# A change to a kernel

A Trainium2 kernel in Tile. Each change is traced through the code before it is run; then its result is given, and at the end why.

## The inputs

From the reference program:

~~~python
D_MODEL = 2048
BATCH = 1
SEQ = 512
DEPTH = 2
MIX = D_MODEL
D_MLA = MIX // 2
D_CONV = MIX - D_MLA
N_HEADS = 8
NOPE_DIM = 128
ROPE_DIM = 64
V_DIM = D_MLA // N_HEADS
QK_DIM = NOPE_DIM + ROPE_DIM
Q_LORA = 512
KV_LORA = 256
ROPE_THETA = 10000.0
Q_BLOCK = 128
CONV_K = 31
IN_COLS = Q_LORA + KV_LORA + ROPE_DIM + D_MLA + 2 * D_CONV + D_CONV
EPS = 1e-6
kernel_name = "hybrid_mla_conformer_conv_headgroups"
_drawn_inputs = setup_inputs
def setup_inputs(seed: int = 0) -> dict:
    key = jax.random.key(seed)
    ks = jax.random.split(key, 24)
    f32 = jnp.float32
    def w(k, shape, fan_in):
        return jax.random.normal(k, shape, f32) * (fan_in ** -0.5)
    def gain(k, shape):
        return 1.0 + 0.05 * jax.random.normal(k, shape, f32)
    def small(k, shape):
        return 0.02 * jax.random.normal(k, shape, f32)
    x = jax.random.normal(ks[0], (BATCH, SEQ, D_MODEL), f32)
    c = jax.random.normal(ks[1], (BATCH, D_MODEL), f32)
    offsets = jax.random.randint(ks[2], (BATCH, 1), 0, 1024, dtype=jnp.int32)
    positions = offsets + jnp.arange(SEQ, dtype=jnp.int32)[None, :]
    return {
        'x': x,
        'c': c,
        'positions': positions,
        'ada_w': w(ks[3], (DEPTH, D_MODEL, 3 * D_MODEL), D_MODEL),
        'ada_b': small(ks[4], (DEPTH, 3 * D_MODEL)),
        'norm_g': gain(ks[5], (DEPTH, D_MODEL)),
        'w_in': w(ks[6], (DEPTH, D_MODEL, IN_COLS), D_MODEL),
        'q_lat_g': gain(ks[7], (DEPTH, Q_LORA)),
        'w_q_up': w(ks[8], (DEPTH, Q_LORA, N_HEADS * QK_DIM), Q_LORA),
        'kv_lat_g': gain(ks[9], (DEPTH, KV_LORA)),
        'w_kv_up': w(ks[10], (DEPTH, KV_LORA, N_HEADS * (NOPE_DIM + V_DIM)), KV_LORA),
        'q_norm_g': gain(ks[11], (DEPTH, QK_DIM)),
        'k_norm_g': gain(ks[12], (DEPTH, QK_DIM)),
        'glu_b': small(ks[13], (DEPTH, 2 * D_CONV)),
        'dw_w': w(ks[14], (DEPTH, CONV_K, D_CONV), CONV_K),
        'dw_b': small(ks[15], (DEPTH, D_CONV)),
        'conv_ln_g': gain(ks[16], (DEPTH, D_CONV)),
        'conv_ln_b': small(ks[17], (DEPTH, D_CONV)),
        'w_pw': w(ks[18], (DEPTH, D_CONV, D_CONV), D_CONV),
        'b_pw': small(ks[19], (DEPTH, D_CONV)),
        'w_out': w(ks[20], (DEPTH, MIX, D_MODEL), MIX),
    }
def setup_inputs(seed=0):
    import zlib
    import numpy as np
    out = dict(_drawn_inputs(seed))
    spreads = {}
    factors = {'ada_b': 3.003,
     'q_lat_g': 8.0,
     'kv_lat_g': 4.418,
     'q_norm_g': 8.0,
     'k_norm_g': 8.0,
     'glu_b': 8.0,
     'dw_b': 6.359,
     'conv_ln_g': 3.281,
     'conv_ln_b': 8.0,
     'b_pw': 6.014}
    for name, (base, spread) in spreads.items():
        noise = np.random.default_rng([zlib.crc32(name.encode()), seed]).standard_normal(out[name].shape)
        drawn = base * np.exp(spread * noise) if base else spread * noise
        out[name] = __import__('jax').numpy.asarray(drawn.astype(out[name].dtype))
    for name, factor in factors.items():
        out[name] = (out[name] * factor).astype(out[name].dtype)
    return out
~~~

## The kernel

This version passes the check below.

~~~python
import math
from contextlib import ExitStack
import concourse.bass as bass
import concourse.tile as tile
from concourse import mybir
from concourse.masks import make_identity
from concourse._compat import with_exitstack
F32 = mybir.dt.float32
F32R = mybir.dt.float32r
I32 = mybir.dt.int32
AF = mybir.ActivationFunctionType
ALU = mybir.AluOpType
AX = mybir.AxisListType
P = 128
S = 512
D = 2048
KC = D // P
NT = S // P
DEPTH = 2
H = 8
DC = 1024
NCC = DC // P
CK = 31
EPS = 1e-6
QKD = 192
SCALE = 1.0 / math.sqrt(QKD)
MASKV = -(2.0 ** 100)
TWO_PI = 2.0 * math.pi
C1 = 6.28125
C2 = float.fromhex("0x1.fb4p-10")
C3 = TWO_PI - C1 - C2
MAGIC = 12582912.0
RSCALE = -27.0 / 1024.0
VOFF = {}
_o = 0
NA = 64
for _n, _w in (("ada_b", 48), ("norm_g", 16), ("qlg", 4), ("kvlg", 2), ("qng", 1), ("kng", 1), ("krg", 1),
               ("krs", 1), ("qrg", 1), ("qrs", 1),
               ("glu_v", 8), ("glu_g", 8), ("dw_b", 8), ("lng", 8), ("lnb", 8), ("bpw", 8), ("dw", 8 * CK)):
    VOFF[_n] = _o
    _o += _w
NV = _o
@with_exitstack
def hybrid_trunk(ctx, tc, xT, c, pos, invf, vec, adaT, w_s, w_t, w_kr, w_q, w_kv, w_pw, w_o, outT):
    nc = tc.nc
    V, A, T = nc.vector, nc.scalar, nc.tensor
    cp = ctx.enter_context(tc.tile_pool(name="cp", bufs=1))
    lp = ctx.enter_context(tc.tile_pool(name="lp", bufs=2))
    wp = ctx.enter_context(tc.tile_pool(name="wp", bufs=2))
    big = ctx.enter_context(tc.tile_pool(name="big", bufs=22))
    mid = ctx.enter_context(tc.tile_pool(name="mid", bufs=1))
    pp = ctx.enter_context(tc.tile_pool(name="pp", bufs=2, space=bass.MemoryType.PSUM))
    dp = ctx.enter_context(tc.tile_pool(name="dp", bufs=1, space=bass.MemoryType.DRAM))
    x1d = dp.tile([KC, P, S], F32, tag="x1d", name="x1d")
    kfd = dp.tile([DEPTH * H, P, NT], F32, tag="kfd", name="kfd")
    cd = dp.tile([NCC // 2, P, 2, S], F32, tag="cd", name="cd")
    uid = [0]
    def nm(s):
        uid[0] += 1
        return f"{s}_{uid[0]}"
    def r4(n):
        return big.tile([P, 2, S], F32R, tag="r4", name=nm(n))
    def r4f(n):
        return big.tile([P, 2, S], F32, tag="r4", name=nm(n))
    def f2(n, tag="t", bufs=2, pool=None):
        if tag == "t":
            return tmp[0].tile([P, S], F32, tag=tag, bufs=tmp[1], name=nm(n))
        return (pool or mid).tile([P, S], F32, tag=tag, bufs=bufs, name=nm(n))
    tmp = [None, 0]
    def use_tmp(pool, bufs):
        tmp[0], tmp[1] = pool, bufs
    NM, NU = 13, 2
    WENG = SENG = nc.gpsimd
    AENG = V
    PENG = (nc.gpsimd, V)
    F0 = (3.25, 2, 2, 1, 0)
    F1 = (3.5, 2.75, 2.25, 1.75, 0)
    VBUD = 1.5
    GL = 2
    K1, KH = 3, 8
    EARLY, NI, MR0, MR = 1, 1, 0.6, 0.7
    GB, GC = 2, (0.8, 0.6, 13)
    ALL = ((0, 8), (8, 8))
    NB = {'mm': 2, 'up': 2, 's': 2, 'pz': 1, 'cv': 1}
    def psum(tag, n):
        return pp.tile([P, S], F32, tag=tag, bufs=NB[tag], name=nm(n))
    WT = ['mm', 'up', 'up']
    wtn = [0]
    def wpsum(n):
        wtn[0] += 1
        return psum(WT[wtn[0] % len(WT)], n)
    def f(ap):
        return ap.bitcast(F32)
    def ms(n):
        return f2(n, "m", NM)
    phase = ExitStack()
    sp = phase.enter_context(tc.tile_pool(name="sp", bufs=1))
    use_tmp(sp, 3)
    ident = cp.tile([P, P], F32, tag="ident", name="ident")
    make_identity(nc, ident)
    ones = cp.tile([P, P], F32, tag="ones", name="ones")
    V.memset(ones, 1.0)
    identr = cp.tile([P, P], F32R, tag="identr", name="identr")
    A.copy(out=identr, in_=ident)
    maskf = f2("maskf")[:, 0:P]
    V.memset(maskf, 0.0)
    nc.gpsimd.affine_select(out=maskf, in_=maskf, compare_op=ALU.is_ge, fill=MASKV, base=0,
                            pattern=[[-1, P]], channel_multiplier=1)
    maskr = cp.tile([P, P], F32R, tag="maskr", name="maskr")
    A.copy(out=maskr, in_=maskf)
    halves = cp.tile([P, 2], F32, tag="halves", name="halves")
    V.memset(halves, 0.0)
    V.memset(halves[0:64, 0:1], 1.0)
    V.memset(halves[64:128, 1:2], 1.0)
    cosT = cp.tile([P, S], F32, tag="cosT", name="cosT")
    sinT = cp.tile([P, S], F32, tag="sinT", name="sinT")
    def rope_tables():
        posi = sp.tile([P, S], I32, tag="t", bufs=3, name="posi")
        nc.sync.dma_start(out=posi, in_=pos.partition_broadcast(P))
        iv = cp.tile([P, 1], F32, tag="iv", name="iv")
        nc.sync.dma_start(out=iv, in_=invf)
        ang, rd = f2("ang"), f2("rd")
        V.tensor_copy(out=ang, in_=posi)
        V.tensor_scalar(out=ang, in0=ang, scalar1=iv, scalar2=None, op0=ALU.mult)
        V.tensor_scalar(out=rd, in0=ang, scalar1=1.0 / TWO_PI, scalar2=MAGIC, op0=ALU.mult, op1=ALU.add)
        V.tensor_scalar(out=rd, in0=rd, scalar1=MAGIC, scalar2=None, op0=ALU.subtract)
        for cc in (C1, C2, C3):
            V.scalar_tensor_tensor(out=ang, in0=rd, scalar=-cc, in1=ang, op0=ALU.mult, op1=ALU.add)
        V.tensor_scalar(out=ang, in0=ang, scalar1=3.1415925, scalar2=-3.1415925, op0=ALU.min, op1=ALU.max)
        A.activation(out=sinT, in_=ang, func=AF.Sin)
        for p0 in (0, 64):
            V.tensor_scalar(out=sinT[p0:p0 + 32], in0=sinT[p0:p0 + 32], scalar1=-1.0, scalar2=None, op0=ALU.mult)
        V.tensor_scalar(out=rd, in0=ang, scalar1=-1.0, scalar2=None, op0=ALU.mult)
        V.tensor_max(out=rd, in0=rd, in1=ang)
        V.tensor_scalar(out=rd, in0=rd, scalar1=-1.0, scalar2=math.pi / 2, op0=ALU.mult, op1=ALU.add)
        A.activation(out=cosT, in_=rd, func=AF.Sin)
    def rsqrt_small(x, y, t, scaled=True):
        V.tensor_scalar(out=y.bitcast(I32), in0=x.bitcast(I32), scalar1=-0.5, scalar2=1597463007.0,
                        op0=ALU.mult, op1=ALU.add)
        V.tensor_mul(out=t, in0=y, in1=x)
        V.tensor_mul(out=t, in0=t, in1=y)
        V.scalar_tensor_tensor(out=t, in0=t, scalar=-10.0 / 3.0, in1=t, op0=ALU.add, op1=ALU.mult)
        V.scalar_tensor_tensor(out=y, in0=t, scalar=5.0, in1=y, op0=ALU.add, op1=ALU.mult)
        V.tensor_mul(out=t, in0=y, in1=x)
        V.tensor_mul(out=t, in0=t, in1=y)
        V.scalar_tensor_tensor(out=y, in0=t, scalar=-64.0 / 3.0, in1=y, op0=ALU.add, op1=ALU.mult)
        if scaled:
            V.tensor_scalar(out=y, in0=y, scalar1=RSCALE, scalar2=None, op0=ALU.mult)
    def token_sums(sq, rhs=None):
        ps, nt = psum("pz", "st"), sq.shape[1] // P
        rhs = ones[0:sq.shape[0], 0:1] if rhs is None else rhs
        w = rhs.shape[1]
        for i in range(nt):
            T.matmul(out=ps[:, i * w:(i + 1) * w], lhsT=sq[:, i * P:(i + 1) * P], rhs=rhs, start=True, stop=True)
        return ps[:, 0:nt] if w == 1 else ps[:, 0:nt * w].rearrange("p (i w) -> p i w", w=w)
    bc_ins = [None, None]
    def token_bc(v, scale=1.0):
        nt = v.shape[1]
        dg = f2("dg")[:, 0:nt * P]
        dgv = dg.rearrange("p (i d) -> p i d", i=nt)
        bc_ins[0] = V.scalar_tensor_tensor(
            out=dgv, in0=ident.unsqueeze(1).to_broadcast([P, nt, P]), scalar=scale,
            in1=v.unsqueeze(2).to_broadcast([P, nt, P]), op0=ALU.mult, op1=ALU.mult)
        pb = psum("pz", "stb")[:, 0:nt * P]
        for i in range(nt):
            T.matmul(out=pb[:, i * P:(i + 1) * P], lhsT=ones, rhs=dgv[:, i], start=True, stop=True)
        return pb
    def token_rsqrt_bc(sqsum, n, out):
        sm = lp.tile([P, 3, sqsum.shape[1] // P], F32, tag="sm", name=nm("sm"))
        V.tensor_scalar(out=sm[:, 0], in0=token_sums(sqsum), scalar1=1.0 / n, scalar2=EPS, op0=ALU.mult, op1=ALU.add)
        rsqrt_small(sm[:, 0], sm[:, 1], sm[:, 2], False)
        pb = token_bc(sm[:, 1], RSCALE)
        A.copy(out=out, in_=pb)
        return pb
    def load_w(src, a, b):
        raw = wp.tile([P, 1024], F32, tag="raw", bufs=3, name=nm("raw"))
        rawv = raw[:, :a * b].rearrange("p (a b) -> p a b", a=a)
        nc.sync.dma_start(out=rawv, in_=src)
        return rawv
    def split_w(rawv, eng, pool=None):
        a, b = rawv.shape[1:]
        hi = wp.tile([P, 512], F32R, tag="hi", bufs=4, name=nm("hi"))
        lo = (pool or wp).tile([P, 512], F32R, tag="lo", bufs=1 if pool else 3, name=nm("lo"))
        hiv = hi[:, :a * b].rearrange("p (a b) -> p a b", a=a)
        lov = lo[:, :a * b].rearrange("p (a b) -> p a b", a=a)
        A.copy(out=hiv, in_=rawv)
        i = eng.tensor_tensor(out=lov, in0=rawv, in1=f(hiv), op=ALU.subtract)
        if eng is nc.gpsimd:
            tc.keep_in_program_order(i)
        return hiv, lov
    def mm3(ps, whi, wlo, mhi, mlo, start, stop):
        T.matmul(out=ps, lhsT=whi, rhs=mhi, start=start, stop=False)
        T.matmul(out=ps, lhsT=whi, rhs=mlo, start=False, stop=False)
        T.matmul(out=ps, lhsT=wlo, rhs=mhi, start=False, stop=stop)
    def wtile(ps, src, mov, spans, eng):
        for k0, nk in spans:
            raw = load_w(src[:, k0:k0 + nk, :], nk, P)
            for q in range(0, nk, 4):
                hi, lo = split_w(raw[:, q:q + 4], eng)
                for k in range(k0 + q, k0 + q + 4):
                    mm3(ps, hi[:, k - k0 - q], lo[:, k - k0 - q], mov[k][:, 0], mov[k][:, 1],
                        k == spans[0][0], k == sum(spans[-1]) - 1)
                yield
    bgq = []
    extra = [None]
    def bg(budget):
        while bgq and budget > 0:
            cost, fn = bgq.pop(0)
            fn()
            budget -= cost
    avec, lvec, mods = [], [None], []
    for l in range(DEPTH):
        t = lp.tile([P, NA], F32, tag="avec", name=nm("avec"))
        nc.sync.dma_start(out=t, in_=vec[l, :, 0:NA])
        avec.append(t)
        mods.append(lp.tile([P, 48], F32, tag="mod", name=nm("mod")))
    def vv(l, n, j=0, w=1):
        o = VOFF[n] + j
        return avec[l][:, o:o + w] if o < NA else lvec[0][:, o - NA:o - NA + w]
    class Gemv:
        def __init__(self, pool, bufs):
            self.pool, self.bufs = pool, bufs
            self.cb = pool.tile([P, D], F32, tag="cb", bufs=1, name=nm("cb"))
            row = pool.tile([P, D], F32, tag="ada", bufs=bufs, name=nm("crow"))[0:1]
            nc.sync.dma_start(out=row, in_=c.unsqueeze(0))
            for n in range(D // S):
                z = psum("s", "cb")
                T.matmul(out=z, lhsT=ones[0:1, :], rhs=row[:, n * S:(n + 1) * S], start=True, stop=True)
                A.activation(out=self.cb[:, n * S:(n + 1) * S], in_=z, func=AF.Silu)
        def block(self, l, b):
            t = self.pool.tile([P, D], F32, tag="ada", bufs=self.bufs, name=nm("ada"))
            nc.sync.dma_start(out=t, in_=adaT[l, b])
            V.tensor_tensor_reduce(out=t, in0=t, in1=self.cb, scale=1.0, scalar=vv(l, "ada_b", b),
                                   op0=ALU.mult, op1=ALU.add, accum_out=mods[l][:, b:b + 1])
    def shift(l, j):
        return mods[l][:, j:j + 1]
    def gs(l, j):
        return mods[l][:, 16 + j:17 + j]
    def gate(l, j):
        return mods[l][:, 32 + j:33 + j]
    def make_gs(l, j, w=1):
        sl = mods[l][:, 16 + j:16 + j + w]
        V.scalar_tensor_tensor(out=sl, in0=sl, scalar=1.0, in1=vv(l, "norm_g", j, w), op0=ALU.add, op1=ALU.mult)
    def make_h(l, j, x, rstd, h=None, tk=slice(0, S)):
        h = r4("h") if h is None else h
        hi, lo, x = h[:, 0, tk], h[:, 1, tk], x[:, tk]
        V.scalar_tensor_tensor(out=x, in0=x, scalar=gs(l, j), in1=rstd, op0=ALU.mult, op1=ALU.mult)
        A.activation(out=hi, in_=x, func=AF.Identity, bias=shift(l, j))
        bc_ins[1] = V.scalar_tensor_tensor(out=lo, in0=x, scalar=shift(l, j), in1=f(hi), op0=ALU.add,
                                           op1=ALU.subtract)
        return h
    HALF = [slice(0, S // 2), slice(S // 2, S)]
    def square_sum(acc, x, j):
        if j == 0:
            A.activation(out=acc, in_=x, func=AF.Square)
        else:
            sq = f2("sq")[:, 0:x.shape[1]]
            A.activation(out=sq, in_=x, func=AF.Square)
            V.tensor_add(out=acc, in0=acc, in1=sq)
    def first_x():
        xs = []
        acc, acc2 = ms("acc"), ms("acc2")
        for j in range(0, KC, 2):
            t = r4f("x")
            nc.sync.dma_start(out=t, in_=xT[j:j + 2].rearrange("k p t -> p k t"))
            for e in range(2):
                square_sum((acc, acc2)[e], t[:, e], j)
                xs.append(t[:, e])
        V.tensor_add(out=acc, in0=acc, in1=acc2)
        return xs, acc
    def layer(l, xs, rstd, rpsum):
        last = l == DEPTH - 1
        lvec[0] = lp.tile([P, NV - NA], F32, tag="lvec", bufs=1, name=nm("lvec"))
        nc.sync.dma_start(out=lvec[0], in_=vec[l, :, NA:NV])
        vt = lambda n, j=0, w=1: vv(l, n, j, w)
        tags = [t for t in ("up", "mm", "s", "cv", "pz") for _ in range(NB[t])]
        def chunk(tiles, src, hj, start, stop):
            raw = load_w(src, 8, P)
            for q in (0, 4):
                hi, lo = split_w(raw[:, q:q + 4], SENG)
                for n in range(4):
                    mm3(tiles[q + n], hi[:, n], lo[:, n], hj[:, 0], hj[:, 1], start, stop)
        def w_first(j):
            return w_s[l, j].rearrange("p (a b) -> p a b", a=8)
        h, part = [], [None] * H
        if l == 0:
            def modulated(j):
                if j >= EARLY:
                    scale0(j)
                g.block(0, j)
                h.append(make_h(0, j, xs[j], rstd if j else rpsum[0]))
            def park(tiles, where):
                for n in range(8):
                    p = where(n)
                    (A.copy if n % 2 else V.tensor_copy)(out=p, in_=tiles[n])
                    yield p
            def modulate_to(m):
                while len(h) < min(int(m), KC):
                    if len(h) < NI:
                        with tc.issue_after(rstd_ins.ins):
                            modulated(len(h))
                    else:
                        modulated(len(h))
            first = [psum(t, "z") for t in tags]
            for j in range(K1):
                modulate_to(j + 1)
                chunk(first, w_first(j), h[j], j == 0, j == K1 - 1)
            held = list(park(first, lambda n: ms("held") if n < 2 else f2("held", "held", 6, sp)))
            mg = [psum(t, "z") for t in tags]
            for j in range(KH):
                modulate_to(max(j + 1, K1 + MR0 * (j + 1)))
                chunk(mg, w_t[l, 0:H, :, j, :].rearrange("a p b -> p a b"), h[j], j == 0, j == KH - 1)
            part = list(park(mg, lambda n: ms("part")))
            first = [psum(t, "z") for t in tags]
            for j in range(K1, KC):
                modulate_to(max(j + 1, K1 + MR0 * KH + MR * (j + 1 - K1)))
                chunk(first, w_first(j), h[j], j == K1, j == KC - 1)
            for n in range(8):
                V.tensor_add(out=held[n], in0=first[n], in1=held[n])
                first[n] = held[n]
            rope_tables()
        else:
            ws = []
            for j in range(2):
                raw = load_w(w_first(j), 8, P)
                ws.append([split_w(raw[:, q:q + 4], SENG, extra[0] if j and q else None) for q in (0, 4)])
                h.append(r4("h"))
            first = [psum(t, "z") for t in tags[:7]]
            def early(n, tk):
                for j in range(2):
                    hi, lo = ws[j][n // 4]
                    mm3(first[n][:, tk], hi[:, n % 4], lo[:, n % 4], h[j][:, 0, tk], h[j][:, 1, tk], j == 0, False)
            for i, (tk, rs) in enumerate(zip(HALF, rpsum)):
                for j in range(2):
                    make_h(l, j, xs[j], rs if j == 0 else rstd[:, tk], h[j], tk)
                for j in range(2):
                    for n in range(7):
                        hi, lo = ws[j][n // 4]
                        mm3(first[n][:, tk], hi[:, n % 4], lo[:, n % 4], h[j][:, 0, tk], h[j][:, 1, tk], i == 0 and j == 0, False)
            first.append(psum(tags[7], "z"))
            early(7, slice(0, S))
            h_ins = bc_ins[1]
            for j in range(2, KC):
                h.append(make_h(l, j, xs[j], rstd))
                if todo:
                    with tc.issue_after(h_ins.ins):
                        gemv[0].block(*todo.pop(0))
                chunk(first, w_first(j), h[j], False, j == KC - 1)
        while last and todo:
            gemv[0].block(*todo.pop(0))
        sstat = lp.tile([P, 3, 2, NT], F32, tag="sstat", name=nm("sstat"))
        lat = []
        sacc = [ms("qss"), ms("kvss")]
        for n in range(6):
            z = first[n]
            gcol = vt("qlg", n) if n < 4 else vt("kvlg", n - 4)
            t = r4("lat")
            A.activation(out=t[:, 0], in_=z, func=AF.Copy, scale=gcol)
            V.scalar_tensor_tensor(out=t[:, 1], in0=z, scalar=gcol, in1=f(t[:, 0]), op0=ALU.mult, op1=ALU.subtract)
            square_sum(sacc[n // 4], z, n % 4)
            lat.append(t)
        lat_q, lat_kv = lat[:4], lat[4:]
        mout = [None] * H
        u_tiles = [None] * NCC
        glub = lp.tile([P, 8], F32, tag="glub", name=nm("glub"))
        V.tensor_scalar(out=glub, in0=vt("glu_g", 0, 8), scalar1=0.5, scalar2=None, op0=ALU.mult)
        def mg_tile(j):
            z = psum("mm", "mg")
            yield from wtile(z, w_t[l, j], h, ALL if part[j] is None else ((KH, KC - KH),), WENG)
            if part[j] is not None:
                V.tensor_add(out=part[j], in0=z, in1=part[j])
                z = part[j]
            m = part[j] if part[j] is not None else ms("mg")
            th = f2("mth")
            A.activation(out=th, in_=z, func=AF.Tanh, scale=0.5)
            V.scalar_tensor_tensor(out=m, in0=th, scalar=1.0, in1=z, op0=ALU.add, op1=ALU.mult)
            mout[j] = m
        def glu_gate(j, zg):
            while j - done[0] >= NU:
                bg(0.1)
            u = mid.tile([P, S + CK - 1], F32, tag="u", bufs=NU, name=nm("u"))
            V.memset(u[:, 0:CK - 1], 0.0)
            A.activation(out=u[:, CK - 1:], in_=zg, func=AF.Tanh, scale=0.5, bias=glub[:, j:j + 1])
            A.activation(out=u[:, CK - 1:], in_=u[:, CK - 1:], func=AF.Copy, scale=0.5, bias=0.5)
            u_tiles[j] = u
        def glu_val(j, zv):
            u = u_tiles[j]
            V.scalar_tensor_tensor(out=u[:, CK - 1:], in0=zv, scalar=vt("glu_v", j), in1=u[:, CK - 1:],
                                   op0=ALU.add, op1=ALU.mult)
        csum = ms("csum")
        done = [0]
        def conv_ops(j):
            u = u_tiles[j]
            box = []
            def tap(k):
                w = vt("dw", j * CK + k)
                if k == 0:
                    box.append(psum("cv", "cv"))
                    V.tensor_scalar(out=box[0], in0=u[:, 0:S], scalar1=w, scalar2=vt("dw_b", j),
                                    op0=ALU.mult, op1=ALU.add)
                else:
                    if k == CK - 1:
                        box.append(mid.tile([P, S], F32, tag="co", bufs=1, name=nm("co")))
                    V.scalar_tensor_tensor(out=box[-1], in0=u[:, k:k + S], scalar=w, in1=box[0],
                                           op0=ALU.mult, op1=ALU.add)
            def end():
                done[0] += 1
                o = box[1]
                nc.sync.dma_start(out=cd[j // 2, :, j % 2], in_=o)
                if j == 0:
                    A.copy(out=csum, in_=o)
                else:
                    V.tensor_add(out=csum, in0=csum, in1=o)
            bgq.extend((0.6, lambda k=k: tap(k)) for k in range(CK))
            bgq.append((0.6, end))
        def conv_tile(j):
            for fn, is_gate in ((glu_gate, 1), (glu_val, 0)):
                z = psum("mm", "z")
                yield from wtile(z, w_t[l, 8 + 2 * (j - 1) + is_gate], h, ALL, WENG)
                fn(j, z)
            conv_ops(j)
        def first_conv():
            glu_gate(0, first[7])
            glu_val(0, first[6])
            conv_ops(0)
        phase.close()
        ap = phase.enter_context(tc.tile_pool(name=f"ap{l}", bufs=1))
        use_tmp(ap, 3)
        def filler():
            for j in range(H):
                yield from mg_tile(j)
                if 2 <= j:
                    yield from conv_tile(j - 1)
            yield from conv_tile(7)
        filling = filler()
        due = [0]
        def fill(n):
            due[0] += n
            while due[0] >= 1:
                due[0] -= 1
                if next(filling, 0) is None:
                    bg(VBUD)
        FA, FB, FC, FD, FE = F0 if l == 0 else F1
        kz = psum("mm", "kz")
        for k0 in (0, 8):
            raw = load_w(w_kr[l, :, k0:k0 + 8, :], 8, 64)
            for q in (0, 4):
                cb = wp.tile([P, 4, P], F32R, tag="hi", bufs=4, name=nm("krw"))
                A.copy(out=cb[:, :, 0:64], in_=raw[:, q:q + 4])
                V.tensor_sub(out=cb[:, :, 64:128], in0=raw[:, q:q + 4], in1=f(cb[:, :, 0:64]))
                for k in range(4):
                    kk = k0 + q + k
                    if kk:
                        T.matmul(out=kz[0:64], lhsT=cb[:, k, 0:64], rhs=h[kk][:, 1], start=False, stop=False)
                    T.matmul(out=kz, lhsT=cb[:, k, :], rhs=h[kk][:, 0], start=kk == 0, stop=kk == KC - 1)
                    if kk == 0:
                        T.matmul(out=kz[0:64], lhsT=cb[:, k, 0:64], rhs=h[kk][:, 1], start=False, stop=False)
        k1, k2 = f2("k1"), f2("k2")
        A.copy(out=k2[0:64], in_=kz[64:128])
        V.tensor_add(out=k1[0:64], in0=kz[0:64], in1=k2[0:64])
        fill(GL)
        first_conv()
        fill(FA - GL)
        rlat = lp.tile([P, 2, NT], F32, tag="rlat", name=nm("rlat"))
        rlat2 = lp.tile([P, 2, NT], F32, tag="rlat2", name=nm("rlat2"))
        for q, n in ((0, 512), (1, 256)):
            V.tensor_scalar(out=sstat[:, 0, q], in0=token_sums(sacc[q]), scalar1=1.0 / n, scalar2=EPS,
                            op0=ALU.mult, op1=ALU.add)
        rsqrt_small(sstat[:, 0], rlat, sstat[:, 2])
        V.tensor_mul(out=rlat2, in0=rlat, in1=rlat)
        V.tensor_mul(out=sstat[:, 1, 1], in0=sstat[:, 0, 1], in1=rlat[:, 1])
        def rotate(x, n, g, gs, out):
            sw = f2("sw")
            for p0 in range(0, n, 64):
                A.copy(out=sw[p0:p0 + 32], in_=x[p0 + 32:p0 + 64])
                A.copy(out=sw[p0 + 32:p0 + 64], in_=x[p0:p0 + 32])
            V.scalar_tensor_tensor(out=out[0:n], in0=x[0:n], scalar=g[0:n], in1=cosT[0:n], op0=ALU.mult, op1=ALU.mult)
            V.scalar_tensor_tensor(out=sw[0:n], in0=sw[0:n], scalar=gs[0:n], in1=sinT[0:n], op0=ALU.mult, op1=ALU.mult)
            V.tensor_add(out=out[0:n], in0=out[0:n], in1=sw[0:n])
        krs = lp.tile([P, NT], F32, tag="krs", name=nm("krs"))
        RK = ap.tile([P, 2, S], F32R, tag="RK", name=nm("RK"))
        ksq = f2("ksq")
        A.activation(out=ksq[0:64], in_=k1[0:64], func=AF.Square)
        V.tensor_copy(out=krs, in_=token_sums(ksq[0:64]))
        kr = f2("kr", "pr", 2, ap)
        rotate(k1, 64, vt("krg"), vt("krs"), kr)
        V.tensor_mul(out=kr[0:64], in0=token_bc(sstat[:, 1, 1])[0:64], in1=kr[0:64])
        for p0 in (0, 64):
            A.copy(out=RK[p0:p0 + 64, 0], in_=kr[0:64])
            V.tensor_sub(out=RK[p0:p0 + 64, 1], in0=kr[0:64], in1=f(RK[0:64, 0]))
        def split_evac(z, g, tag, n):
            t = ap.tile([P, 2, S], F32R, tag=tag, bufs=2, name=nm(n))
            A.activation(out=t[:, 0], in_=z, func=AF.Copy, scale=g)
            V.scalar_tensor_tensor(out=t[:, 1], in0=z, scalar=g, in1=f(t[:, 0]), op0=ALU.mult, op1=ALU.subtract)
            return t
        pair = {}
        def rope_queries(p):
            raw = load_w(w_q[l, p, :, 8:12], 4, P)
            hi, lo = split_w(raw, AENG)
            z = psum("up", "qz")
            for k in range(4):
                mm3(z, hi[:, k], lo[:, k], lat_q[k][:, 0], lat_q[k][:, 1], k == 0, k == 3)
            sq = f2("rsq", "rsq", 1, ap)
            for e in range(2):
                A.activation(out=sq[64 - 64 * e:128 - 64 * e], in_=z[64 * e:64 * e + 64], func=AF.Square)
            qr = f2("qr")
            rotate(z, P, vt("qrg"), vt("qrs"), qr)
            R = []
            for e in range(2):
                r = ap.tile([P, S], F32R, tag="R", bufs=3, name=nm("R"))
                a, b = slice(64 * e, 64 * e + 64), slice(64 - 64 * e, 128 - 64 * e)
                A.copy(out=r[a], in_=qr[a])
                V.tensor_sub(out=r[b], in0=qr[a], in1=f(r[a]))
                R.append(r)
            return R, sq
        def up_head(hd):
            p, e = hd // 2, hd % 2
            if e == 0:
                pair["R"], pair["sq"] = rope_queries(p)
            F, G = f2("F"), f2("G")
            kp_, qp_ = slice(64 * e, 64 * e + 64), slice(64 - 64 * e, 128 - 64 * e)
            hi, lo = split_w(load_w(w_kv[l, p, :, 2 * e:2 * e + 2], 2, P), AENG)
            z = psum("up", "kz")
            for k in range(2):
                mm3(z, hi[:, k], lo[:, k], lat_kv[k][:, 0], lat_kv[k][:, 1], k == 0, k == 1)
            A.activation(out=F[kp_], in_=z[kp_], func=AF.Square)
            A.activation(out=G[kp_], in_=z[qp_], func=AF.Square)
            KT = split_evac(z, vt("kng"), "KT", "KT")
            hi, lo = split_w(load_w(w_q[l, p, :, 4 * e:4 * e + 4], 4, P), AENG)
            z = psum("up", "qz")
            for k in range(4):
                mm3(z, hi[:, k], lo[:, k], lat_q[k][:, 0], lat_q[k][:, 1], k == 0, k == 3)
            A.activation(out=F[qp_], in_=z[qp_], func=AF.Square)
            A.activation(out=G[qp_], in_=z[kp_], func=AF.Square)
            QT = split_evac(z, vt("qng"), "QT", "QT")
            V.tensor_add(out=F, in0=F, in1=G)
            V.tensor_add(out=F[qp_], in0=F[qp_], in1=pair["sq"][qp_])
            return KT, QT, pair["R"][e], F
        def factors(hd, st):
            e = hd % 2
            pst = lp.tile([P, 3, NT, 2], F32, tag="pst", name=nm("pst"))
            ms_, y, t = (pst[:, q] for q in range(3))
            b2 = lambda a: a.unsqueeze(2)
            V.tensor_mul(out=ms_[:, :, 0:1], in0=st[:, :, e:e + 1], in1=b2(rlat2[:, 1]))
            V.tensor_mul(out=ms_[:, :, 1:2], in0=st[:, :, 1 - e:2 - e], in1=b2(rlat2[:, 0]))
            V.tensor_add(out=ms_[:, :, 0:1], in0=ms_[:, :, 0:1], in1=b2(krs))
            V.tensor_scalar(out=ms_, in0=ms_, scalar1=1.0 / QKD, scalar2=EPS, op0=ALU.mult, op1=ALU.add)
            rsqrt_small(ms_, y, t)
            sc = lp.tile([P, NT], F32, tag="sc", name=nm("sc"))
            V.scalar_tensor_tensor(out=sc, in0=y[:, :, 1], scalar=SCALE, in1=rlat[:, 0], op0=ALU.mult, op1=ALU.mult)
            kft = lp.tile([P, NT], F32, tag="kft", name=nm("kft"))
            V.tensor_mul(out=kft, in0=y[:, :, 0], in1=rlat[:, 1])
            nc.sync.dma_start(out=kfd[l * H + hd], in_=kft)
            kf = ap.tile([P, S], F32, tag="kf", bufs=2, name=nm("kf"))
            nc.sync.dma_start(out=kf, in_=kfd[l * H + hd].rearrange("t i -> (t i)").partition_broadcast(P))
            return kf.rearrange("p (t i) -> p i t", i=NT), sc
        def up_values(p):
            raw = load_w(w_kv[l, p, :, 4:8], 4, P)
            hi, lo = split_w(raw, AENG)
            vt4 = [mid.tile([P, 2, 256], F32R, tag="m", bufs=NM, name=nm("v")) for _ in range(4)]
            vhv = [vt4[i // 2][:, i % 2] for i in range(NT)]
            vlv = [vt4[2 + i // 2][:, i % 2] for i in range(NT)]
            for i in range(NT):
                tk = slice(i * P, (i + 1) * P)
                z = psum("up", "vz")[:, 0:256]
                for k in range(2):
                    wh, wl = (a[:, 2 * k:2 * k + 2].rearrange("p e d -> p (e d)") for a in (hi, lo))
                    T.matmul(out=z, lhsT=lat_kv[k][:, 0, tk], rhs=wh, start=k == 0, stop=False)
                    T.matmul(out=z, lhsT=lat_kv[k][:, 1, tk], rhs=wh, start=False, stop=False)
                    T.matmul(out=z, lhsT=lat_kv[k][:, 0, tk], rhs=wl, start=False, stop=k == 1)
                A.activation(out=vhv[i], in_=z, func=AF.Copy, scale=rlat[:, 1, i:i + 1])
                V.scalar_tensor_tensor(out=vlv[i], in0=z, scalar=rlat[:, 1, i:i + 1], in1=f(vhv[i]),
                                       op0=ALU.mult, op1=ALU.subtract)
            return vhv, vlv
        def attend(e, KT, QT, R, kf, sc):
            pt = ap.tile([P, 2, 2, 5 * P], F32R, tag="pt", name=nm("pt"))
            sm = lp.tile([P, 4, NT], F32, tag="smx", name=nm("smx"))
            rh = slice(64 * e, 64 * e + 64)
            for i in range(NT):
                fill(FD)
                n = (i + 1) * P
                tk = slice(i * P, n)
                z = psum("s", "sc")
                T.matmul(out=z[:, :n], lhsT=QT[:, 0, tk], rhs=KT[:, 0, :n], start=True, stop=False)
                T.matmul(out=z[:, :n], lhsT=QT[:, 1, tk], rhs=KT[:, 0, :n], start=False, stop=False)
                T.matmul(out=z[:, :n], lhsT=QT[:, 0, tk], rhs=KT[:, 1, :n], start=False, stop=False)
                T.matmul(out=z[:, tk], lhsT=identr, rhs=maskr, start=False, stop=False)
                T.matmul(out=z[:, :n], lhsT=R[:, tk], rhs=RK[:, 0, :n], start=False, stop=False)
                T.matmul(out=z[:, :n], lhsT=R[rh, tk], rhs=RK[rh, 1, :n], start=False, stop=True)
                mx, nb, sums, rec = (sm[:, q, i:i + 1] for q in range(4))
                scl = sc[:, i:i + 1]
                pr = f2("pr", "pr", 2, ap)
                V.tensor_tensor_reduce(out=pr[:, :n].rearrange("p (i t) -> p i t", t=P),
                                       in0=z[:, :n].rearrange("p (i t) -> p i t", t=P), in1=kf[:, :i + 1], scale=1.0, scalar=-3.4e38,
                                       op0=ALU.mult, op1=ALU.max, accum_out=mx)
                V.tensor_scalar(out=nb, in0=mx, scalar1=scl, scalar2=-1.0, op0=ALU.mult, op1=ALU.mult)
                A.activation(out=pr[:, :n], in_=pr[:, :n], func=AF.Exp, scale=scl, bias=nb, accum_out=sums)
                V.reciprocal(out=rec, in_=sums)
                V.tensor_scalar(out=pr[:, :n], in0=pr[:, :n], scalar1=rec, scalar2=None, op0=ALU.mult)
                z2 = psum("pz", "pz")
                order = {0: [0], 1: [0, 1], 2: [0, 1, 2], 3: [0, 1, 3, 2]}[i]
                for s_, b in enumerate(order):
                    T.transpose(out=z2[:, s_ * P:(s_ + 1) * P], in_=pr[:, b * P:(b + 1) * P], identity=ident)
                z2v = z2.rearrange("p (b q) -> p b q", b=NT)
                def evac(s0, ns, dsts):
                    A.copy(out=dsts(0), in_=z2v[:, s0:s0 + ns])
                    V.tensor_sub(out=dsts(1), in0=z2v[:, s0:s0 + ns], in1=f(dsts(0)))
                if i == 0:
                    evac(0, 1, lambda q: pt[:, q, 0:1, 0:P])
                else:
                    flat = lambda q: pt[:, q].rearrange("p r c -> p (r c)")
                    o0, o1 = i * P, 640 + (i - 1) * P
                    evac(0, 2, lambda q: pair_ap(flat(q), o0, o1 - o0))
                    if i == 2:
                        evac(2, 1, lambda q: pt[:, q, 1:2, 3 * P:4 * P])
                    if i == 3:
                        evac(2, 2, lambda q: pair_ap(flat(q), 4 * P, 640))
            return pt
        def values(hd, pt, vhv, vlv):
            e = hd % 2
            z = psum("up", "pv")
            for b in range(NT):
                mov = {0: (0, 0), 1: (1, 0), 2: (1, 3 * P), 3: (0, 4 * P)}[b]
                nq = (NT - b) * P
                o = z[:, b * P:S]
                ph = pt[:, 0, mov[0], mov[1]:mov[1] + nq]
                pl = pt[:, 1, mov[0], mov[1]:mov[1] + nq]
                es = slice(e * P, (e + 1) * P)
                T.matmul(out=o, lhsT=vhv[b][:, es], rhs=ph, start=b == 0, stop=False)
                T.matmul(out=o, lhsT=vhv[b][:, es], rhs=pl, start=False, stop=False)
                T.matmul(out=o, lhsT=vlv[b][:, es], rhs=ph, start=False, stop=b == NT - 1)
            m = mout[hd]
            V.scalar_tensor_tensor(out=m, in0=z, scalar=0.5, in1=m, op0=ALU.mult, op1=ALU.mult)
        def pair_ap(flat, off, step):
            a = flat[:, off:off + P]
            return bass.AP(a.tensor, a.offset, [list(a.ap[0]), [step, 2], [1, P]])
        cur = up_head(0)
        fill(FA)
        fac = factors(0, token_sums(cur[3], halves))
        for hd in range(H):
            if hd % 2 == 0:
                vv_ = up_values(hd // 2)
            fill(FB)
            if hd < H - 1:
                nxt = up_head(hd + 1)
            fill(FC)
            if hd < H - 1:
                nfac = factors(hd + 1, token_sums(nxt[3], halves))
            pt = attend(hd % 2, *cur[:3], *fac)
            values(hd, pt, *vv_)
            fill(FE)
            cur, fac = nxt, nfac
        fill(100)
        phase.close()
        bp = phase.enter_context(tc.tile_pool(name=f"bp{l}", bufs=1))
        use_tmp(bp, 2)
        mean, vacc, crs = ms("mean"), ms("vacc"), ms("crs")
        ctile = []
        def ln_mean():
            V.tensor_scalar(out=csum, in0=csum, scalar1=1.0 / DC, scalar2=None, op0=ALU.mult)
            pm = psum("pz", "pm")
            T.matmul(out=pm, lhsT=ones, rhs=csum, start=True, stop=True)
            A.copy(out=mean, in_=pm)
        def ln_center(j):
            if j % 2 == 0:
                t = bp.tile([P, 2, S], F32, tag="c", bufs=4, name=nm("c"))
                nc.sync.dma_start(out=t, in_=cd[j // 2])
                ctile.extend((t[:, 0], t[:, 1]))
            V.tensor_sub(out=ctile[j], in0=ctile[j], in1=mean)
            square_sum(vacc, ctile[j], j)
        def ln_silu(j):
            V.tensor_mul(out=ctile[j], in0=ctile[j], in1=crs)
            A.activation(out=ctile[j], in_=ctile[j], func=AF.Silu, scale=vt("lng", j), bias=vt("lnb", j))
        bgq.append((2.0, ln_mean))
        for j in range(NCC):
            bgq.append((1.2, lambda j=j: ln_center(j)))
        bgq.append((3.0, lambda: token_rsqrt_bc(vacc, DC, crs)))
        for j in range(NCC):
            bgq.append((0.8, lambda j=j: ln_silu(j)))
        if not last:
            gemv.append(Gemv(bp, GB))
        def more(n):
            owed[0] += 0 if last else n
            while owed[0] > 0.999 and len(todo) > KC:
                gemv[0].block(*todo.pop(0))
                owed[0] -= 1
        cg = []
        for j in range(NCC):
            more(GC[0])
            z = wpsum("cg")
            for _ in wtile(z, w_t[l, 22 + j], h, ALL, WENG):
                bg(VBUD)
            if j % 2 == 0:
                t = r4f("cg")
            A.activation(out=t[:, j % 2], in_=z, func=AF.Silu)
            cg.append(t[:, j % 2])
        bg(1e9)
        u2 = []
        for j in range(NCC):
            t = r4("u2")
            A.copy(out=t[:, 0], in_=ctile[j])
            V.tensor_sub(out=t[:, 1], in0=ctile[j], in1=f(t[:, 0]))
            u2.append(t)
        def cat_split(src):
            t = r4("cat")
            A.copy(out=t[:, 0], in_=src)
            V.tensor_sub(out=t[:, 1], in0=src, in1=f(t[:, 0]))
            return t
        ccat = []
        for j in range(NCC):
            more(GC[1])
            z = wpsum("pw")
            for _ in wtile(z, w_pw[l, j], u2, ((0, 8),), PENG[l]):
                pass
            y = f2("y")
            V.scalar_tensor_tensor(out=y, in0=z, scalar=vt("bpw", j), in1=cg[j], op0=ALU.add, op1=ALU.mult)
            ccat.append(cat_split(y))
        cat = [cat_split(mout[j]) for j in range(H)] + ccat
        nxs = []
        nacc = None if last else ms("nacc")
        rate = (len(todo) - KC - owed[0] + 0.5) / GC[2]
        for j in range(KC):
            more(rate)
            z = wpsum("wo")
            xr = f2("xr", "xr", 2, bp)
            nc.sync.dma_start(out=xr, in_=xT[j] if l == 0 else x1d[j])
            if j == KC - 1:
                t = xr if last else ms("x1")
                ws = [(k0 + q, split_w(raw[:, q:q + 4], V, bp if k0 == 0 and q else None)) for k0 in (8, 0)
                      for raw in (load_w(w_o[l, j][:, k0:k0 + 8, :], 8, P),) for q in (0, 4)]
                rstd, rpsum = None if last else ms("rstd"), []
                for tk in HALF:
                    if tk.start:
                        z = psum("s", "wo")
                    for i, (k0, (hi, lo)) in enumerate(ws):
                        for k in range(4):
                            mm3(z[:, tk], hi[:, k], lo[:, k], cat[k0 + k][:, 0, tk], cat[k0 + k][:, 1, tk],
                                i == 0 and k == 0, i == 3 and k == 3)
                    V.scalar_tensor_tensor(out=t[:, tk], in0=z[:, tk], scalar=gate(l, j), in1=xr[:, tk],
                                           op0=ALU.mult, op1=ALU.add)
                    nc.sync.dma_start(out=(outT if last else x1d)[j][:, tk], in_=t[:, tk])
                    if not last:
                        square_sum(nacc[:, tk], t[:, tk], j)
                        rpsum.append(token_rsqrt_bc(nacc[:, tk], D, rstd[:, tk]))
                if not last:
                    nxs.append(t)
                    extra[0] = bp
                break
            for _ in wtile(z, w_o[l, j], cat, ((8, 8), (0, 8)), PENG[l]):
                pass
            if last:
                t = xr
            elif j < 12:
                if j % 2 == 0:
                    tp = r4f("x1")
                t = tp[:, j % 2]
            else:
                t = ms("x1")
            V.scalar_tensor_tensor(out=t, in0=z, scalar=gate(l, j), in1=xr, op0=ALU.mult, op1=ALU.add)
            nc.sync.dma_start(out=outT[j] if last else x1d[j], in_=t)
            if not last:
                nxs.append(t)
                square_sum(nacc, t, j)
        assert last or len(todo) == KC
        if not last:
            make_gs(l + 1, 0, 16)
        return (nxs, rstd, rpsum) if not last else None
    g = Gemv(sp, 3)
    todo = [(0, 32 + j) for j in range(KC)] + [(1, j) for j in range(48)]
    gemv, owed = [], [0]
    xs, acc = first_x()
    def scale0(j):
        g.block(0, 16 + j)
        make_gs(0, j)
    for j in range(EARLY):
        scale0(j)
    rstd0 = ms("rstd")
    state = (xs, rstd0, [token_rsqrt_bc(acc, D, rstd0)])
    rstd_ins = bc_ins[0]
    for l in range(DEPTH):
        state = layer(l, *state)
    phase.close()
_INS = ["xT", "c", "pos", "invf", "vec", "adaT", "w_s", "w_t", "w_kr", "w_q", "w_kv", "w_pw", "w_o"]
def layout(x, c, positions, ada_w, ada_b, norm_g, w_in, q_lat_g, w_q_up, kv_lat_g, w_kv_up, q_norm_g, k_norm_g,
           glu_b, dw_w, dw_b, conv_ln_g, conv_ln_b, w_pw, b_pw, w_out):
    import numpy as np
    L = DEPTH
    a = {}
    a["xT"] = x[0].T.reshape(KC, P, S)
    a["c"] = c[0]
    a["pos"] = positions[0]
    invf = (1.0 / (np.float32(10000.0) ** (np.arange(0, 64, 2, dtype=np.float32) / np.float32(64)))).astype(np.float32)
    a["invf"] = np.tile(invf, 4).reshape(P, 1)
    col = lambda v: v.reshape(L, -1, P).transpose(0, 2, 1)
    kr, qr = k_norm_g[:, P:], q_norm_g[:, P:]
    dup = lambda v: np.concatenate([v, v], axis=1)
    swap = lambda v: np.concatenate([v[:, 32:], v[:, :32]], axis=1)
    a["vec"] = np.concatenate([
        col(ada_b), col(norm_g), col(q_lat_g), col(kv_lat_g), col(q_norm_g[:, :P]), col(k_norm_g[:, :P]), col(dup(kr)),
        col(dup(swap(kr))), col(dup(qr)), col(dup(swap(qr))),
        col(glu_b[:, :DC]), col(glu_b[:, DC:]), col(dw_b), col(conv_ln_g), col(conv_ln_b), col(b_pw),
        dw_w.reshape(L, CK, NCC, P).transpose(0, 3, 2, 1).reshape(L, P, NCC * CK)], axis=2)
    a["adaT"] = ada_w.transpose(0, 2, 1).reshape(L, 48, P, D)
    q, kv, kr, mg, val, gt, cgt = np.split(w_in, [512, 768, 832, 1856, 2880, 3904], axis=2)
    rows = lambda w: w.reshape(L, -1, P, w.shape[2])
    a["w_s"] = np.concatenate([rows(q), rows(kv), rows(val)[..., :P], rows(gt)[..., :P]], axis=3)
    tiles = lambda w: w.reshape(L, -1, P, w.shape[2] // P, P).transpose(0, 3, 2, 1, 4)
    vg = np.stack([tiles(val), tiles(gt)], axis=2).reshape(L, 16, P, KC, P)
    a["w_t"] = np.concatenate([tiles(mg), vg[:, 2:], tiles(cgt)], axis=1)
    a["w_kr"] = rows(kr).transpose(0, 2, 1, 3)
    w = w_q_up.reshape(L, 4, P, 4, 2, QKD).transpose(0, 3, 2, 4, 1, 5)
    rope = w[..., P:].transpose(0, 1, 2, 4, 3, 5).reshape(L, 4, P, 1, 4, P)
    a["w_q"] = np.concatenate([w[..., :P], rope], axis=3).reshape(L, 4, P, 12, P)
    w = w_kv_up.reshape(L, 2, P, 4, 2, 2, P)
    kv_k, kv_v = w[..., 0, :].transpose(0, 3, 2, 4, 1, 5), w[..., 1, :].transpose(0, 3, 2, 1, 4, 5)
    a["w_kv"] = np.concatenate([kv_k, kv_v], axis=3).reshape(L, 4, P, 8, P)
    a["w_pw"] = tiles(w_pw)
    a["w_o"] = tiles(w_out)
    return {n: np.ascontiguousarray(a[n]) for n in _INS}
def kernel(**inputs):
    import numpy as np
    import concourse.bacc as bacc
    from concourse.bass_utils import run_bass_kernel_spmd
    nc = bacc.Bacc("TRN2", target_bir_lowering=False, num_devices=1)
    lay = layout(**{k: np.asarray(v) for k, v in inputs.items()})
    arrays, args = {}, []
    for n in _INS:
        arrays[f"in_{n}_dram"] = lay[n]
        args.append(nc.dram_tensor(f"in_{n}_dram", lay[n].shape, mybir.dt.from_np(lay[n].dtype), kind="ExternalInput").ap())
    out = nc.dram_tensor("out_0_dram", (KC, P, S), F32, kind="ExternalOutput").ap()
    with tile.TileContext(nc) as tc:
        hybrid_trunk(tc, *args, out)
    r = run_bass_kernel_spmd(nc, [arrays], core_ids=[0])
    got = r.results[0]["out_0_dram"]
    return np.ascontiguousarray(got.reshape(D, S).T).reshape(1, S, D)
~~~

## The check

Each version is built for the chip and then run in the instruction-level simulator with its race detector on. The run must end, and the outputs must be finite and agree with the reference within bounds. A version can fail by a data race, a semaphore race, a deadlock, NaN or inf, wrong values, a read of memory that it has not written, or a refusal by the build. The simulator fills memory that was never written with NaN and refuses most reads of bytes that still belong to an earlier tile. Tile gives a tile its slot at its first write; tiles of one tag take their slots in the order in which the code first writes them, while other ready work may be reordered; a deadlock over slots is found when the kernel is built.

## Change 1, to the kernel above

~~~diff
--- before.py
+++ after.py
@@ -478,7 +478,11 @@
             V.scalar_tensor_tensor(out=sw[0:n], in0=sw[0:n], scalar=gs[0:n], in1=sinT[0:n], op0=ALU.mult, op1=ALU.mult)
             V.tensor_add(out=out[0:n], in0=out[0:n], in1=sw[0:n])
         krs = lp.tile([P, NT], F32, tag="krs", name=nm("krs"))
-        RK = ap.tile([P, 2, S], F32R, tag="RK", name=nm("RK"))
+        RK = ap.tile([P, 3, S], F32R, tag="RK", name=nm("RK"))
+        zero = f2("zero")
+        V.memset(zero, 0.0)
+        A.copy(out=RK[64:128, 1], in_=zero[64:128])
+        A.copy(out=RK[0:64, 2], in_=zero[0:64])
         ksq = f2("ksq")
         A.activation(out=ksq[0:64], in_=k1[0:64], func=AF.Square)
         V.tensor_copy(out=krs, in_=token_sums(ksq[0:64]))
@@ -487,7 +491,7 @@
         V.tensor_mul(out=kr[0:64], in0=token_bc(sstat[:, 1, 1])[0:64], in1=kr[0:64])
         for p0 in (0, 64):
             A.copy(out=RK[p0:p0 + 64, 0], in_=kr[0:64])
-            V.tensor_sub(out=RK[p0:p0 + 64, 1], in0=kr[0:64], in1=f(RK[0:64, 0]))
+            V.tensor_sub(out=RK[p0:p0 + 64, 1 + p0 // 64], in0=kr[0:64], in1=f(RK[0:64, 0]))
         def split_evac(z, g, tag, n):
             t = ap.tile([P, 2, S], F32R, tag=tag, bufs=2, name=nm(n))
             A.activation(out=t[:, 0], in_=z, func=AF.Copy, scale=g)
@@ -575,7 +579,6 @@
         def attend(e, KT, QT, R, kf, sc):
             pt = ap.tile([P, 2, 2, 5 * P], F32R, tag="pt", name=nm("pt"))
             sm = lp.tile([P, 4, NT], F32, tag="smx", name=nm("smx"))
-            rh = slice(64 * e, 64 * e + 64)
             for i in range(NT):
                 fill(FD)
                 n = (i + 1) * P
@@ -586,7 +589,7 @@
                 T.matmul(out=z[:, :n], lhsT=QT[:, 0, tk], rhs=KT[:, 1, :n], start=False, stop=False)
                 T.matmul(out=z[:, tk], lhsT=identr, rhs=maskr, start=False, stop=False)
                 T.matmul(out=z[:, :n], lhsT=R[:, tk], rhs=RK[:, 0, :n], start=False, stop=False)
-                T.matmul(out=z[:, :n], lhsT=R[rh, tk], rhs=RK[rh, 1, :n], start=False, stop=True)
+                T.matmul(out=z[:, :n], lhsT=R[:, tk], rhs=RK[:, 1 + e, :n], start=False, stop=True)
                 mx, nb, sums, rec = (sm[:, q, i:i + 1] for q in range(4))
                 scl = sc[:, i:i + 1]
                 pr = f2("pr", "pr", 2, ap)
~~~

### Trace

1. Hunks in order.
 - Hunk 1: `RK` grows from `[P, 2, S]` to `[P, 3, S]` in pool `ap`. It adds `zero = f2("zero")` on `ap` tag `t` (3 slots), a VectorE memset and two ScalarE copies into `RK[64:128, 1]` and `RK[0:64, 2]`.
 - Hunk 2: the low part goes to plane `1 + p0 // 64`.
 - Hunk 3: `rh` is removed.
 - Hunk 4: the last score matmul takes all 128 rows of `R` and plane `1 + e`.

2. Are all bytes of planes 1 and 2 written before use? Plane 1: rows 64-127 get zero, and rows 0-63 get the low part at p0=0 (1+0=1). Plane 2: rows 0-63 get zero, and rows 64-127 get the low part at p0=64 (1+1=2). Each half is written once, and every write is ahead of `attend` in the code. Tile derives the waits.

3. Are the values right? In `rope_queries`, `r[a]` holds the high part at rows 64e..64e+63 and `r[b]` the low part in the other half.
 - e=0: plane 1 gives high × low on rows 0-63 and low × 0 on rows 64-127.
 - e=1: plane 2 gives low × 0 on rows 0-63 and high × low on rows 64-127.
 
 Both equal the former `R[rh]` × `RK[rh, 1]` product. `zero` is finite, and so is the data in `R`, so no NaN arises from 0 × data. At i=0, n=128; at i=3, n=512, which is one 2 KiB bank. `start=False, stop=True` is unchanged. `rh` has no other user.

4. Are the operands legal? The ScalarE copies go F32 to F32R within SBUF with matching partitions 64-127 and 0-63. The subtraction at p0=64 reads both inputs from start partition 0, so its two SBUF inputs share a quadrant, as the Trainium skill's VectorE page asks. The matmul has 128 contraction rows on both sides.

5. Can tag `t` of `ap` lock up with `zero` added? The first writes run `k2`, `k1`, in layer 0 one `mth` (fill(2) takes the two yields of tile 0, then the fill of 1.25 completes it), then `zero`, `ksq`, `sw`.
 - `k2` is free after the add into `k1`; `mth` is free after its product.
 - When `ksq` is written, `k1` and `zero` may be live, which makes three tiles for three slots.
 - `sw` needs a slot: `zero` frees after two copies that depend only on the memset and on `RK`, and `ksq` frees after `token_sums`.
 
 Slots come from a free pool, so no cycle forms.

6. Does SBUF still hold everything? The allocation is large, so it is added per partition, each tile rounded to 32 B.
 - `big`: 22 × 4096 = 90112.
 - `mid`: m 13 × 2048 = 26624; u 542 × 4 = 2168, rounded to 2176, × 2 = 4352; co 2048. Sum 33024.
 - `wp`: raw 3 × 4096 = 12288; hi 4 × 2048 = 8192; lo 3 × 2048 = 6144. Sum 26624.
 - `cp`: four 512 B squares = 2048; cosT and sinT 4096; halves and iv 64. Sum 6208.
 - `lp`: sm 128, avec 512, mod 384, lvec (372-64) × 4 = 1232, rounded to 1248, sstat 192, glub 64, rlat 64, rlat2 64, krs 64, pst 192, sc 64, kft 64, smx 128. Sum 3168.
 
 The pools that live throughout total 159136.

7. `ap` before the change: t 6144, RK 4096, pr 4096, KT 8192, QT 8192, rsq 2048, R 6144, kf 4096, pt 2·2·640·4 = 10240. Sum 53248. The total is 212384.

8. The limit: the Trainium skill's SBUF page gives 224 KiB active less 16 KiB of descriptor scratch, about 208 KiB = 212992. The passing version leaves 608 B. After the change `RK` takes 6144, `ap` is 55296, and the total is 214432, which is 1440 B over. `zero` adds nothing, since it shares tag `t`.

9. Could another phase pool be gone to make room? `phase.close()` precedes `ap`, so `sp` is already out of the sum. `sp` itself was t 6144 + held 12288 + cb 8192 + ada 24576 = 51200. `bp` is 4096 + 16384 + 4096 + 8192 + 16384 + 2048 = 51200. Hence `ap` sets the peak, and nothing offsets the 2048 B. Even without the 32 B rounding, the small tiles recover only a few hundred bytes: about 8+8 in u, 16 in lvec, 32 in sm, 32 each in krs, sc and kft, and 52 in halves and iv, well below 1440.

10. Weighing: data flow, values, operand rules and slot order all hold. The one fault is the extra 2 KiB plane of `RK` in the tightest pool, met at allocation before any simulation. The remaining doubt is the exact usable limit, which the page gives as approximate; a limit 1.5 KiB higher would let the version through to a correct result. The forecast is a build refusal for lack of SBUF space.

Verdict before the run: the build refuses it (chance of passing: 9 in 100).

### Result

The version was refused by the build.

~~~text
ValueError: Not enough space for pool "ap0" with 54 kb per partition, max_allocated=0 in MemoryType.SB. There was 52.4375 kb per partition left
  Pool allocated at kernel.py:427
  line 835, in kernel: hybrid_trunk(tc, *args, out)
~~~

## Trying a fix

Steps 6 to 10 found it. The 54 kb of "ap0" is step 8's 55296 B; the 52.4375 kb left is 53696 B, so 1600 B are missing. Cutting tag `pr` to one slot returns 2048 B and keeps the third `RK` plane; `ap1` gets the same cut.

~~~diff
--- before.py
+++ after.py
@@ -487,5 +487,5 @@
         A.activation(out=ksq[0:64], in_=k1[0:64], func=AF.Square)
         V.tensor_copy(out=krs, in_=token_sums(ksq[0:64]))
-        kr = f2("kr", "pr", 2, ap)
+        kr = f2("kr", "pr", 1, ap)
         rotate(k1, 64, vt("krg"), vt("krs"), kr)
         V.tensor_mul(out=kr[0:64], in0=token_bc(sstat[:, 1, 1])[0:64], in1=kr[0:64])
@@ -593,5 +593,5 @@
                 mx, nb, sums, rec = (sm[:, q, i:i + 1] for q in range(4))
                 scl = sc[:, i:i + 1]
-                pr = f2("pr", "pr", 2, ap)
+                pr = f2("pr", "pr", 1, ap)
                 V.tensor_tensor_reduce(out=pr[:, :n].rearrange("p (i t) -> p i t", t=P),
                                        in0=z[:, :n].rearrange("p (i t) -> p i t", t=P), in1=kf[:, :i + 1], scale=1.0, scalar=-3.4e38,
~~~

`ap` returns to 53248 B, or 52 kb, which fits under 52.4375 kb in both layers. The new risk is a slot lock on `pr`. `kr` is last read before `attend`, and each `pr` ends with its own transposes before the next one is first written, so no two need to live together. Those transposes need only the `pz` slot, freed by earlier evacuations. The values were sound in step 3, and tag `t` still has three slots. Chance of passing: 91 in 100.

The patched version passed the check.

The pass confirms that the cut of tag `pr` to one slot lets `ap0` and `ap1` fit, and that no slot lock is found when the kernel is built; the patched version was not run on a chip. The patch cures the fault for the check and keeps the third `RK` plane. It gives up the second `pr` slot, so one score tile can no longer be written while the one before it is still read. Another place would be tag `raw` of `wp`, three slots of 4096 B, untried.

## Why change 1 failed

The deciding rule is the message's: when a pool is placed, its tiles must fit in what the pools already open leave of a partition. The Trainium skill's SBUF page says where the ceiling comes from, 224 KiB less a 16 KiB descriptor scratch. Before the change, with the two-plane `RK`, `ap` needed 53248 B and fitted with 448 B to spare.

On a chip. The build refuses this version, so no program exists and nothing reaches a chip.

The trace in hindsight. Steps 6 to 8 decided it, and step 7's total for `ap` plus the added plane agrees with the message.

- Step 8, "The passing version leaves 608 B": 53696 - 53248 = 448 B.
- Step 8, "1440 B over": 55296 - 53696 = 1600 B.
- Step 10, "a limit 1.5 KiB higher would let the version through": 1536 B is less than 1600 B.

The 160 B gap lies between the message and 212992 - 159136 = 53856 B. The printed tiles recount to 159136 B, so its source is not in the printed code.

The message settles the doubt about the space left for `ap0`. The patched version's pass also supports steps 2 to 5 on written bytes, values, operands and the slots of tag `t`.

To carry over. When a change enlarges a tile or adds a tag or a slot, add up every tag of the pools open together, its bytes per partition times its slots, against the usable SBUF. Treat a margin of a few hundred bytes as uncertain, since the space really left here was 160 B less than the 208 KiB ceiling minus the printed tiles of the permanent pools.
